# A change to a kernel

A Trainium2 kernel in Tile for eight cores. Each change is traced through the code before it is run; then its result is given, and at the end why.

## The inputs

From the reference program:

~~~python
D_MODEL = 2048
BATCH = 1
SEQ = 256
DEPTH = 1
DEC_BATCH = 1
DEC_SEQ = 256
PAST_LEN = 128
HEAD_DIM = 128
NA_HEADS = 8
GQA_Q_HEADS = 8
GQA_KV_HEADS = 2
GRID_W = 64
NA_ROWS_MAX = 8
NA_COLS = 16
NA_QCOL_BLOCK = 16
NA_KCOL_BLOCK = NA_QCOL_BLOCK + NA_COLS
Q_BLOCK = 128
ROPE_THETA = 10000.0
PLE_DIM = 256
D_FF = -(-8 * D_MODEL // (3 * 256)) * 256
RMS_EPS = 1e-6
NEG_INF = -1e30
NA_WIDTH = NA_HEADS * HEAD_DIM
GQA_Q_WIDTH = GQA_Q_HEADS * HEAD_DIM
GQA_KV_WIDTH = GQA_KV_HEADS * HEAD_DIM
IN_COLS = 3 * NA_WIDTH + GQA_Q_WIDTH + 2 * GQA_KV_WIDTH + 2 * D_MODEL
kernel_name = "hybrid_natten_gqa_sandwich_encoder"
_drawn_inputs = setup_float32
def setup_float32(seed: int = 0) -> dict:
    key = jax.random.key(0)
    ks = jax.random.split(key, 24)
    f32 = jnp.float32
    def w(k, shape, fan_in):
        return jax.random.normal(k, shape, f32) * fan_in ** -0.5
    def gain(k, shape):
        return 1.0 + 0.1 * jax.random.normal(k, shape, f32)
    return {
        "x_prompt": jax.random.normal(ks[0], (BATCH, SEQ, D_MODEL), f32),
        "x_sample": jax.random.normal(ks[1], (DEC_BATCH, DEC_SEQ, D_MODEL), f32),
        "p_prompt": jax.random.normal(ks[2], (DEPTH, BATCH, SEQ, PLE_DIM), f32),
        "p_sample": jax.random.normal(ks[3], (DEPTH, DEC_BATCH, DEC_SEQ, PLE_DIM), f32),
        "g_pre_mix": gain(ks[4], (DEPTH, D_MODEL)),
        "w_in": w(ks[5], (DEPTH, D_MODEL, IN_COLS), D_MODEL),
        "rpb": 0.1 * jax.random.normal(ks[6], (DEPTH, NA_HEADS, 2 * NA_ROWS_MAX - 1, 2 * NA_COLS - 1), f32),
        "g_q": gain(ks[7], (DEPTH, HEAD_DIM)),
        "g_k": gain(ks[8], (DEPTH, HEAD_DIM)),
        "w_branch_a": w(ks[9], (DEPTH, NA_WIDTH, D_MODEL), NA_WIDTH),
        "w_branch_b": w(ks[10], (DEPTH, GQA_Q_WIDTH, D_MODEL), GQA_Q_WIDTH),
        "w_out": w(ks[11], (DEPTH, D_MODEL, D_MODEL), D_MODEL),
        "g_post_mix": gain(ks[12], (DEPTH, D_MODEL)),
        "g_pre_ffn": gain(ks[13], (DEPTH, D_MODEL)),
        "w_ffn_in": w(ks[14], (DEPTH, D_MODEL, 2 * D_FF), D_MODEL),
        "w_ffn_out": w(ks[15], (DEPTH, D_FF, D_MODEL), D_FF),
        "g_post_ffn": gain(ks[16], (DEPTH, D_MODEL)),
        "w_ple": w(ks[17], (DEPTH, PLE_DIM, D_MODEL), PLE_DIM),
        "w_ple_gate": w(ks[18], (DEPTH, D_MODEL, D_MODEL), D_MODEL),
        "g_ple": gain(ks[19], (DEPTH, D_MODEL)),
    }
def setup_float32(seed=0):
    import zlib
    import numpy as np
    out = dict(_drawn_inputs(seed))
    spreads = {}
    factors = {}
    for name, (base, spread) in spreads.items():
        noise = np.random.default_rng([zlib.crc32(name.encode()), seed]).standard_normal(out[name].shape)
        drawn = base * np.exp(spread * noise) if base else spread * noise
        out[name] = __import__('jax').numpy.asarray(drawn.astype(out[name].dtype))
    for name, factor in factors.items():
        out[name] = (out[name] * factor).astype(out[name].dtype)
    return out
def setup_inputs():
    return {k: jnp.asarray(v).astype(jnp.bfloat16) for k, v in setup_float32(0).items()}
~~~

## The kernel

This version passes the check below. Parts that the changes do not touch are left out, as marked.

~~~python
import math
from contextlib import ExitStack, contextmanager
import ml_dtypes
import numpy as np
from concourse import mybir
import concourse.bass as bass
A = mybir.AluOpType
F = mybir.ActivationFunctionType
AX = mybir.AxisListType
BF = mybir.dt.bfloat16
F32 = mybir.dt.float32
G = [list(range(8))]
D = 2048
EPS = 1e-6
SCALE = 1.0 / math.sqrt(128.0)
def input_shard_spec():
    c = ("core_a", "core_b", "hbm")
    spec = {n: (None, None, c) for n in ("w_branch_a", "w_branch_b", "w_out", "w_ffn_out", "w_ple", "w_ple_gate")}
    for n in ("g_post_mix", "g_post_ffn", "g_ple"):
        spec[n] = (None, c)
    return spec
def rope_tables():
    t = np.arange(256)
    inv = 10000.0 ** (-np.arange(0, 64, 2, dtype=np.float32) / 64.0)
    cos, sin = [], []
    for pos in (t // 64, t % 64):
        ang = pos.astype(np.float32)[:, None] * inv[None, :]
        cos += [np.cos(ang), np.cos(ang)]
        sin += [-np.sin(ang), np.sin(ang)]
    return np.concatenate(cos + sin, axis=1).astype(np.float32)
def na_mask():
    qc = (np.arange(128) % 64)[:, None]
    kc = np.arange(64)[None, :]
    cs = np.clip(qc - 8, 0, 48)
    return np.where((kc >= cs) & (kc < cs + 16), 0.0, -1e30).astype(np.float32)
def kernel(tc, ins, outs):
    nc = tc.nc
    pid = nc.partition_id()
    V, S, P, T = nc.vector, nc.scalar, nc.gpsimd, nc.tensor
    SYNC = mybir.DependencyInfo(mybir.DependencyClass.Sync, mybir.DependencyReason.DATA)
# ... lines 41 to 50 left out
    with (
        tc.sbuf_pool(name="wp", bufs=1) as wp,
        tc.sbuf_pool(name="cp", bufs=1) as cp,
        tc.tile_pool(name="dr", bufs=1, space=bass.MemoryType.DRAM) as dr,
# ... lines 55 to 58 left out
    ):
        es = ExitStack()
        tp = ep = es.enter_context(tc.sbuf_pool(name="ep", bufs=2))
        def last_send():
            return next(i for i in reversed(nc.cur_bb.bb.instructions)
                        if i.engine == mybir.EngineType.Pool and "Broadcast" in type(i).__name__)
        def hold(stream):
            tc.hold_ready_signals(G, last_send(), stream=stream)
        def mm():
            return pmm.tile([128, 2, 256], F32, name="mm")
        chain = []
        def wload(out, in_, depth=4, after=None):
            i = nc.sync.dma_start(out=out, in_=in_)
            if len(chain) >= depth:
                tc.add_manual_dep(i.ins, chain[-depth].ins.name, SYNC, reason="throttle")
            if after is not None:
                tc.add_manual_dep(i.ins, after.ins.name, SYNC, reason="throttle")
            chain.append(i)
        es2 = ExitStack()
        es2.enter_context(tc.manual_schedule(engines={mybir.EngineType.PE, mybir.EngineType.DVE, mybir.EngineType.Activation}))
        idb = cp.tile([128, 128], BF, name="idb")
        S.dma_start(out=idb[:], in_=c_idb[:, :])
        grow = cp.tile([32, 128], BF, name="grow")
        S.dma_start(out=grow[0:16, :], in_=ins["g_pre_mix"][0].rearrange("(k p) -> k p", p=128))
        S.dma_start(out=grow[16:32, :], in_=ins["g_pre_ffn"][0].rearrange("(k p) -> k p", p=128))
        idf = cp.tile([128, 128], F32, name="idf")
        P.dma_start(out=idf[:], in_=c_idf[:, :])
        grow2 = cp.tile([4, 128], BF, name="grow2")
        P.dma_start(out=grow2[0:2, :], in_=ins["g_post_mix"][0].rearrange("(k p) -> k p", p=128))
        P.dma_start(out=grow2[2:4, :], in_=ins["g_post_ffn"][0].rearrange("(k p) -> k p", p=128))
        z = ep.tile([7, 128], BF, name="z", bufs=1)
        V.memset(z[:], 0.0)
        def bc_load(name, src, n):
            t = cp.tile([128, n], BF, name=name)
            a = src[0:1, :]
            P.dma_start(out=t[:], in_=bass.AP(a.tensor, a.offset, [[0, 128], [1, n]]))
            return t
        xin = (ins["x_prompt"][0], ins["x_sample"][0])
        xtok = []
        for s in range(2):
            xt_ = wp.tile([128, 2, D], BF, name=f"xtok{s}", tag="ag", bufs=3)
            xtok.append(xt_)
        def xload(s, t):
            wload(xtok[s][:, t, :], xin[s][t * 128:(t + 1) * 128, :])
        wi = ins["w_in"][0]
        def wsl(c0, n):
            return wi[:, bass.ds(c0, n)].rearrange("(k p) n -> p k n", p=128)
        wqkv = wp.tile([128, 16, 768], BF, name="wqkv", tag="wq_fa")
        c1 = wp.tile([128, 16384], BF, name="c1", tag="c1")
# ... lines 108 to 124 left out
        wpl = wp.tile([128, 2, 256], BF, name="wpl")
        gple = cp.tile([128, 256], BF, name="gple")
# ... lines 127 to 129 left out
        r1 = wp.tile([128, 32, 256], BF, name="r1", tag="r1")
# ... lines 131 to 135 left out
        wf = wp.tile([128, 16, 1408], BF, name="wf")
        wfi = ins["w_ffn_in"][0]
        def wf_load(dst, c0, n, k, nk, depth=3, after=None):
            wload(wf[:, k:k + nk, dst:dst + n],
                  wfi[k * 128:(k + nk) * 128, bass.ds(pid * 704 + c0, n)].rearrange("(k p) n -> p k n", p=128), depth, after)
# ... lines 141 to 146 left out
        def wf_load2(k0, k1, after=None):
            for k in range(k0, k1, 2):
                wf_load(256, 256, 256, k, 2, 2, after)
                wf_load(1024, 5632 + 256, 256, k, 2, 2, after)
        wf_load2(0, 4)
        c2 = wp.tile([128, 16384], BF, name="c2", tag="c1")
# ... lines 153 to 155 left out
        wfo = wp.tile([128, 44, 256], BF, name="wfo", tag="r1")
        def wfo_load(after):
            wfov = ins["w_ffn_out"][0].rearrange("(r f) n -> r f n", f=704)
            for j in range(5):
                for h in range(2):
                    wload(wfo[:, j * 8 + 4 * h:j * 8 + 4 * h + 4, :],
                          wfov[4 * h:4 * h + 4, j * 128:(j + 1) * 128, :].rearrange("r p n -> p r n"), 2, after)
            wrest = wfov[:, 640:704, :].rearrange("(m two) p n -> two p m n", two=2)
            for h in range(2):
                wload(wfo[64 * h:64 * h + 64, 40:44, :], wrest[h], 2, after)
            for k in range(0, 16, 4):
                wload(wpg[:, k:k + 4, :], wpgr[:, k:k + 4, :], 2)
        P.dma_start(out=z[:, 48:79], in_=ins["rpb"][0].rearrange("h a b -> (h a) b")[bass.ds(pid * 15 + 4, 7), :])
        ropek = ep.tile([128, 1, 256], F32, name="ropek", bufs=1)
        P.dma_start(out=ropek[:, 0, :], in_=c_rope[bass.ds((pid % 2) * 128, 128), :])
        sel = cp.tile([128, 2], F32, name="sel")
# ... lines 172 to 174 left out
        cb = ep.tile([128, 576], F32, name="cb", bufs=1)
# ... lines 176 to 178 left out
        rep = dr.tile([7, 64, 128], BF, name="rep")
        P.dma_start(out=rep[:], in_=z[:].rearrange("p (o f) -> p o f", o=1).to_broadcast([7, 64, 128]))
        ones = cp.tile([128, 1], BF, name="ones")
        V.memset(ones[:], 1.0)
        mh = cp.tile([128, 2], F32, name="mh")
        P.memset(mh[:], -0.5)
        gT = cp.tile([128, 36], F32, name="gT")
        gpm = cp.tile([128, 2], F32, name="gpm")
        warm = ep.tile([128, 256], BF, name="warm", tag="gtmp")
        V.memset(warm[:], 1.0)
        pw = pst.tile([128, 256], F32, name="st")
        for _ in range(18):
            T.matmul(pw[:], warm[:, 0:128], warm[:], start=True, stop=True)
        pg = ptr.tile([128, 1024], BF, name="tr")
        T.transpose(pg[:, 0:32], grow[:], idb[0:32, 0:32])
        V.tensor_copy(gT[:, 0:32], pg[:, 0:32])
        def post_gains():
            pg = ptr.tile([128, 1024], BF, name="tr")
            T.transpose(pg[:, 0:4], grow2[:], idb[0:4, 0:4])
            V.tensor_copy(gT[:, 32:36], pg[:, 0:4])
            V.tensor_scalar(out=gpm[:], in0=gT[:, 32:34], scalar1=0.5, scalar2=None, op0=A.mult)
        def rstd(dst, ss, n, scale):
            m = tp.tile([128, 2], F32, name="rs_m")
            V.tensor_scalar(out=m[:, 0:n], in0=ss, scalar1=scale, scalar2=EPS, op0=A.mult, op1=A.add)
            return P.tensor_tensor(out=dst, in0=m[:, 0:n], in1=mh[:, 0:n], op=A.pow)
        def bcast(r, name, dt=F32):
            ps = pst.tile([128, 256], F32, name="st")
            for t in range(2):
                T.matmul(ps[:, t * 128:(t + 1) * 128], r[:, t:t + 1].to_broadcast([128, 128]), idf[:], start=True, stop=True)
            o = tp.tile([128, 256], dt, name=name)
            V.tensor_copy(o[:], ps[:])
            return o
        xT = wp.tile([128, 16, 512], BF, name="xT")
        rs0 = cp.tile([128, 4], F32, name="rs0")
        rb0 = [None, None]
        ss4 = [tp.tile([128, 2, 2], F32, name="ss4") for _ in range(2)]
        def x_sq(s, t, hs=(0, 1)):
            for h in hs:
                junk = tp.tile([128, D // 2], BF, name="junk", bufs=1)
                S.activation(out=junk[:], in_=xtok[s][:, t, h * 1024:(h + 1) * 1024], func=F.Square,
                             accum_out=ss4[s][:, h, t:t + 1])
        xps = {}
        def x_tr(s, t):
            xps[s, t] = []
            for h in range(2):
                ps = (ptr, patt)[t].tile([128, 8, 128], BF, name=("tr", "att")[t])
                for k in range(8):
                    kk = h * 8 + k
                    T.transpose(ps[:, k, :], xtok[s][:, t, kk * 128:(kk + 1) * 128], idb[:])
                c = slice((2 * s + t) * 128, (2 * s + t + 1) * 128)
                V.tensor_tensor(out=xgT[:, h * 8:h * 8 + 8, c], in0=ps[:],
                                in1=gT[:, h * 8:h * 8 + 8].rearrange("p (k o) -> p k o", o=1).to_broadcast([128, 8, 128]),
                                op=A.mult)
                xps[s, t].append(ps)
        def x_cp(s, t):
            c = slice((2 * s + t) * 128, (2 * s + t + 1) * 128)
            for h in range(2):
                S.copy(xT[:, h * 8:h * 8 + 8, c], xps[s, t][h][:])
        def x_rs(s):
            ss = tp.tile([128, 2], F32, name="ssx")
            V.tensor_tensor(out=ss[:], in0=ss4[s][:, 0, :], in1=ss4[s][:, 1, :], op=A.add)
            return rstd(rs0[:, 2 * s:2 * s + 2], ss[:], 2, 1.0 / D)
        def rbc(s):
            o = ep.tile([128, 256], F32, name=f"rb0_{s}", bufs=1)
            ps = pst.tile([128, 256], F32, name="st")
            for t in range(2):
                T.matmul(ps[:, t * 128:(t + 1) * 128], rs0[:, 2 * s + t:2 * s + t + 1].to_broadcast([128, 128]), idf[:],
                         start=True, stop=True)
            V.tensor_copy(o[:], ps[:])
            rb0[s] = o
        tg = cp.tile([128, 2, 2, 512], BF, name="tg")
        def b2(ap):
            return ap.rearrange("p (o f) -> p o f", o=1).to_broadcast([128, 2, 256])
        def gate_mm(ps, gi, s, c):
            for k in range(16):
                T.matmul(ps[:, c, :], wg[:, k, gi * 256 + c * 128:gi * 256 + (c + 1) * 128],
                         xgT[:, k, s * 256:(s + 1) * 256], start=(k == 0), stop=(k == 15))
        def gate_t(ps, s, t, h):
            for k in range(8 * h, 8 * h + 8):
                for c in range(2):
                    T.matmul(ps[:, c, t * 128:(t + 1) * 128], wg[:, k, c * 128:(c + 1) * 128],
                             xgT[:, k, (2 * s + t) * 128:(2 * s + t + 1) * 128],
                             start=(k == 0 and c == 0 and t == 0), stop=(k == 15), skip_group_check=True)
        def gate_fin(ps, gi, s):
            t_ = tp.tile([128, 2, 256], BF, name="gtmp")
            V.tensor_tensor(out=t_[:], in0=ps[:], in1=b2(rb0[s][:]), op=A.mult)
            S.activation(out=tg[:, gi, :, s * 256:(s + 1) * 256], in_=t_[:], func=F.Tanh, scale=0.5)
        xsel = ep.tile([128, 16, 128], BF, name="xsel", tag="x4k", bufs=1)
        rsel = ep.tile([128, 2], F32, name="rsel", bufs=1)
        ga0, ga1 = mm(), mm()
        x_sq(0, 0)
        x_tr(0, 0)
# ... lines 271 to 295 left out
        def rope_tab(tab, g, n):
            C, Sn = tab[:, :, 0:128], tab[:, :, 128:256]
            gb = g[:].rearrange("p (o f) -> p o f", o=1).to_broadcast([128, n, 128])
            P.tensor_tensor(out=C, in0=C, in1=gb, op=A.mult)
            for t in range(n):
                sv = Sn[:, t, :].rearrange("p (a b c) -> p a b c", a=2, b=2)
                gv = g[:].rearrange("p (a b c) -> p a b c", a=2, b=2)
                for b in range(2):
                    P.tensor_tensor(out=sv[:, :, b, :], in0=sv[:, :, b, :], in1=gv[:, :, 1 - b, :], op=A.mult)
            return C, Sn
        def norm_rope(src, n, r, C, Sn, out):
            ss = tp.tile([128, 2], F32, name="ssq")
            jk = tp.tile([128, 128], BF, name="jk")
            for t in range(n):
                S.activation(out=jk[:], in_=src[:, t, :], func=F.Square, scale=r[:, t:t + 1], accum_out=ss[:, t:t + 1])
            t1 = tp.tile([128, 2, 128], F32, name="rt1", bufs=1)
            t2 = tp.tile([128, 2, 128], F32, name="rt2", bufs=1)
            V.tensor_tensor(out=t1[:, 0:n], in0=src, in1=C, op=A.mult)
            fac = tp.tile([128, 2], F32, name="fac")
# ... lines 315 to 322 left out
            def fin():
                V.tensor_tensor(out=fac[:, 0:n], in0=fac[:, 0:n], in1=r, op=A.mult)
                for t in range(n):
                    V.tensor_scalar(out=out[:, t, :], in0=t1[:, t, :], scalar1=fac[:, t:t + 1], scalar2=None, op0=A.mult)
# ... lines 327 to 329 left out
        with tc.issue_after(pow_b.ins):
            bt = ep.tile([128, 2, 256], BF, name="bt", bufs=1)
            for h in range(2):
                for t in range(2):
                    src = bass.AP(rep.tensor, rep[:].offset + (3 - 2 * t - h) * 8192 + 63, [[127, 64], [8192, 4], [1, 64]])
                    P.dma_start(out=bt[64 * h:64 * h + 64, t, :].rearrange("p (a b) -> p a b", a=4), in_=src)
        pkv = mm()
        for k in range(16):
            T.matmul(pkv[:, 0, :], xsel[:, k, :], wqkv[:, k, 512:768], start=(k == 0), stop=(k == 15))
        rbc(1)
        gate_fin(ga1, 0, 1)
        kvp = ep.tile([128, 2, 128], BF, name="kvp", bufs=1)
        kn = ep.tile([128, 2, 128], BF, name="kn", tag="at")
        vt = ep.tile([128, 2, 128], BF, name="vt", tag="at")
        rv = ep.tile([128, 1], F32, name="rv", bufs=1)
# ... lines 345 to 351 left out
        with tc.issue_after(pow_k.ins):
            ptok = ep.tile([128, 4, 256], BF, name="ptok", tag="junk", bufs=1)
            for s, n in enumerate(("p_prompt", "p_sample")):
                P.dma_start(out=ptok[:, 2 * s:2 * s + 2, :], in_=ins[n][0, 0].rearrange("(t p) f -> p t f", p=128))
        qk = ep.tile([128, 2, 2, 256], BF, name="qk", bufs=1)
        def qk_mm(ps, s, i, k0, k1):
            for k in range(k0, k1):
                T.matmul(ps[:, i, :], wqkv[:, k, i * 128:(i + 1) * 128], xgT[:, k, s * 256:(s + 1) * 256],
                         start=(k == 0), stop=(k == 15))
        def qk_fin(ps, s):
            V.tensor_tensor(out=qk[:, s, :, :], in0=ps[:], in1=b2(rb0[s][:]), op=A.mult)
        qps = mm()
        qk_mm(qps, 0, 0, 0, 16)
        kfin()
        qk_mm(qps, 0, 1, 0, 16)
        qk_fin(qps, 0)
        qps = mm()
        qk_mm(qps, 1, 0, 0, 16)
        pk = ptr.tile([128, 1024], BF, name="tr")
# ... lines 371 to 374 left out
        kvall = ep.tile([128, 8, 2, 128], BF, name="kvall", tag="x4k", bufs=1)
# ... lines 376 to 378 left out
        kvs = ep.tile([128, 4, 2, 128], BF, name="kvs", bufs=1)
        va = ep.tile([128, 4, 128], BF, name="va", bufs=1)
        qn = ep.tile([128, 4, 128], BF, name="qn", bufs=1)
        qbT = ep.tile([128, 2, 256], BF, name="qbT", bufs=1)
        def vq(s):
            ps = mm()
            for t in range(2):
                tt = 2 * s + t
                for k in range(16):
                    T.matmul(ps[:, t, :], xgT[:, k, tt * 128:(tt + 1) * 128], wqkv[:, k, 256:512],
                             start=(k == 0), stop=(k == 15))
            return ps
        def vq_fin(ps, s):
            for t in range(2):
                S.mul(va[:, 2 * s + t, :], ps[:, t, 0:128], rs0[:, 2 * s + t:2 * s + t + 1])
            norm_rope(ps[:, :, 128:256], 2, rs0[:, 2 * s:2 * s + 2], Cq, Sq, qn[:, 2 * s:2 * s + 2, :])[1]()
        def qtr(s):
            pq = ptr.tile([128, 1024], BF, name="tr")
            for t in range(2):
                T.transpose(pq[:, t * 128:(t + 1) * 128], qn[:, 2 * s + t, :], idb[:])
            V.tensor_copy(qbT[:, s, :], pq[:, 0:256])
        biasm = ep.tile([128, 2, 256], F32, name="biasm", bufs=1)
        def scores(s, kind):
            ps = patt.tile([128, 2, 256], F32, name="att")
# ... lines 403 to 408 left out
            mx = tp.tile([128, 2], F32, name="mx")
            nm = tp.tile([128, 2], F32, name="nm")
            if kind == 0:
                sc = tp.tile([128, 2, 256], F32, name="f512")
# ... lines 413 to 418 left out
            pe = tp.tile([128, 2, 256], BF, name="pe")
            sm = tp.tile([128, 2], F32, name="sm")
# ... lines 421 to 424 left out
        def norm_p(st):
            pe, sm = st
            V.reciprocal(sm[:], sm[:])
            for t in range(2):
                V.tensor_scalar(out=pe[:, t, :], in0=pe[:, t, :], scalar1=sm[:, t:t + 1], scalar2=None, op0=A.mult)
        def p_tr(st):
            pe = st[0]
            pt = ptr.tile([128, 1024], BF, name="tr")
            for kt in range(2):
                for t in range(2):
                    T.transpose(pt[:, kt * 256 + t * 128:kt * 256 + (t + 1) * 128], pe[:, t, kt * 128:(kt + 1) * 128], idb[:])
            pT = tp.tile([128, 2, 256], BF, name="pT")
            V.tensor_copy(pT[:].rearrange("p a b -> p (a b)"), pt[:, 0:512])
            return pT
        STR = ("A", "B")
        def agtile(name):
            return wp.tile([128, 8, 2, 256], BF, name=name, tag="ag", bufs=3)
        atall = [agtile("atall0"), agtile("atall1")]
        def pv(s, kind, pT):
            po = patt.tile([128, 2, 256], F32, name="att")
            for kt in range(2):
                v = va[:, 2 * s + kt, :] if kind == 0 else kvs[:, 2 * s + kt, 1, :]
                T.matmul(po[:, 0, :], v, pT[:, kt, :], start=(kt == 0), stop=(kt == 1))
            at = tp.tile([128, 256], BF, name="at", tag="at")
            S.copy(at[:], po[:, 0, :])
            full = atall[s]
            with tc.collective(replica_groups=G, shared_outs=[full[:, :, kind, :]], sems=1, stream=f"at{s}{kind}") as cc:
                inc = cc.remote_dma_broadcast_einops(full[:, :, kind, :], at[:], remote_sem=cc.sems[0],
                                                     repeat="R p f -> S p R f")
                cc.wait_inc(cc.sems[0], inc, acquire=[full[:, :, kind, :]])
        eT = cp.tile([128, 4, 256], BF, name="eT")
        def e_mm(s):
            pp = ptr.tile([128, 2, 512], BF, name="tr")
            for t in range(2):
                for k in range(2):
                    T.transpose(pp[:, k, t * 128:(t + 1) * 128], ptok[:, 2 * s + t, k * 128:(k + 1) * 128], idb[:])
            pT2 = tp.tile([128, 2, 256], BF, name="pT")
            V.tensor_copy(pT2[:], pp[:, :, 0:256])
            return pT2
        def e_fin(s, pT2):
            ps = mm()
            for t in range(2):
                for k in range(2):
                    T.matmul(ps[:, t, :], pT2[:, k, t * 128:(t + 1) * 128], wpl[:, k, :], start=(k == 0), stop=(k == 1))
            S.copy(eT[:, 2 * s:2 * s + 2, :], ps[:])
        def branch_mm(ps, s, br):
            for c in range(2):
                for r in range(8):
                    T.matmul(ps[:, c, :], wba[:, br * 8 + r, c * 128:(c + 1) * 128], atall[s][:, r, br, :],
                             start=(r == 0), stop=(r == 7))
# ... lines 475 to 487 left out
        vq_fin(vps, 1)
        gb = mm()
        gate_mm(gb, 1, 0, 0)
        pv(0, 0, pT)
# ... lines 492 to 500 left out
        gate_fin(gb, 1, 0)
        gb = mm()
        gate_mm(gb, 1, 1, 0)
        gq1 = scores(1, 1)
        pT = p_tr(gq0)
        norm_p(gq1)
        pe0 = e_mm(0)
        psA = mm()
        branch_mm(psA, 0, 0)
        pv(0, 1, pT)
# ... lines 511 to 517 left out
        pre = ep.tile([128, 1], BF, name="pre", bufs=1)
# ... lines 519 to 521 left out
        pre2 = lp.tile([128, 1], BF, name="pre2", bufs=1)
        eg = lp.tile([128, 4, 256], BF, name="eg", bufs=1)
        hloc = lp.tile([128, 2, 512], F32, name="hloc", bufs=1)
        mmc = [0]
        def mm5():
            mmc[0] += 1
            if mmc[0] % 5 in (2, 4):
                return patt.tile([128, 2, 256], F32, name="att")
            return mm()
        def hook(hooks, key):
            if key in hooks:
                hooks[key]()
        mall = []
        for s in range(2):
# ... lines 536 to 543 left out
            u = tp.tile([128, 2, 256], F32, name="f512")
            V.scalar_tensor_tensor(out=u[:], in0=tg[:, 0, :, ts], scalar=1.0, in1=ps[:], op0=A.add, op1=A.mult)
            m2 = tp.tile([128, 2, 256], BF, name="m2")
            with tc.collective(replica_groups=G, shared_outs=[full[:]], sems=2, stream=f"m{s}") as cc:
                for c in range(2):
# ... lines 549 to 552 left out
                    u2 = tp.tile([128, 256], F32, name="u2", tag="gs", bufs=2)
# ... lines 554 to 560 left out
        def bk(ap, n):
            return ap.rearrange("p (o f) -> p o f", o=1).to_broadcast([128, n, 256])
        def send(cc, i, dst, src):
            inc = cc.remote_dma_broadcast_einops(dst, src, remote_sem=cc.sems[i], repeat="R p f -> S p R f")
            cc.wait_inc(cc.sems[i], inc, acquire=[dst])
        class Stat:
            def __init__(self, s, name, scale=1.0 / D):
                self.s, self.name, self.scale = s, name, scale
            def mm(self, sq, cc=None, sem=0):
                ps = pst.tile([128, 256], F32, name="st")
                for t in range(2):
                    for c in range(2):
                        T.matmul(ps[:, t:t + 1], sq[:, c, t * 128:(t + 1) * 128], ones[:], start=(c == 0), stop=(c == 1))
                o = tp.tile([128, 2], F32, name="stl")
                self.cp = V.tensor_copy(o[:], ps[:, 0:2])
                if cc is None:
                    self.send(o)
                else:
                    send(cc, sem, self.rec[:], o[:])
            def alloc(self):
                self.rec = tp.tile([128, 8, 2], F32, name="strec", bufs=4)
            def send(self, o):
                self.alloc()
                with tc.collective(replica_groups=G, shared_outs=[self.rec[:]], sems=1, stream="s" + STR[self.s]) as cc:
                    send(cc, 0, self.rec[:], o[:])
            def red(self):
                sm = tp.tile([128, 2], F32, name="stsum")
                V.reduce_sum(sm[:], self.rec[:].rearrange("p r t -> p t r"), axis=AX.X)
                self.r = tp.tile([128, 2], F32, name="str")
                self.pow = rstd(self.r[:], sm[:], 2, self.scale)
            def bc(self):
                ps = ptr.tile([128, 512], F32, name="tr")[:, 0:256]
                for t in range(2):
                    T.matmul(ps[:, t * 128:(t + 1) * 128], self.r[:, t:t + 1].to_broadcast([128, 128]), idf[:],
                             start=True, stop=True)
                return ps
        class Sandwich:
            def __init__(self, s, gcol, sqs, name):
                self.s, self.gcol, self.sqs, self.name = s, gcol, sqs, name
                self.pay = tp.tile([128, 2, 256], BF, name="pay")
                self.sq = tp.tile([128, 2, 256], BF, name="sq")
                self.full = agtile(f"{name}all{s}")
                self.st = Stat(s, name)
            def sqc(self, ps, c):
                self.mmps = ps
                S.activation(out=self.sq[:, c, :], in_=ps[:, 0, :], func=F.Square, scale=self.sqs)
            def pay_c(self, c):
                if self.name == "mix" and self.s and c:
                    S.mul(self.pay[:, c, :], self.mmps[:, 0, :], self.gcol[:, c:c + 1])
                else:
                    V.tensor_scalar(out=self.pay[:, c, :], in0=self.mmps[:, 0, :], scalar1=self.gcol[:, c:c + 1], scalar2=None,
                                    op0=A.mult)
                send(self.cc, c, self.full[:, :, c, :], self.pay[:, c, :])
            def c0(self, ps):
                self.sqc(ps, 0)
                self.st.alloc()
                self.cm = tc.collective(replica_groups=G, shared_outs=[self.full[:], self.st.rec[:]], sems=3, stream=f"x{self.s}")
                self.cc = self.cm.__enter__()
                self.pay_c(0)
                if self.name == "mix" and self.s == 0:
                    hold("x1")
            def c1(self, ps):
                self.sqc(ps, 1)
            def stat_mm(self):
                self.st.mm(self.sq, self.cc, 2)
                self.pay_c(1)
                self.cm.__exit__(None, None, None)
                if self.name == "mix":
                    for n in (("sA", "f0", "g0"), ("sB", "f1", "g1"))[self.s]:
                        hold(n)
                if self.name == "y" and self.s == 1:
                    hold("z")
            def red(self):
                self.st.red()
            def bc(self):
                self.ps = self.st.bc()
                self.rbb = tp.tile([128, 256], BF, name="rbb")
                V.tensor_copy(self.rbb[:], self.ps)
            def views(self, c, r0, n, t=None):
                t0, nt = (0, 256) if t is None else (t * 128, 128)
                ts = slice(self.s * 256 + t0, self.s * 256 + t0 + nt)
                return (self.full[:, r0:r0 + n, c, t0:t0 + nt],
                        xT[:, :, ts].rearrange("p (r c) f -> p r c f", c=2)[:, r0:r0 + n, c, :])
            def cmul(self, c, r0, n, t=None):
                fv, xv = self.views(c, r0, n, t)
                rb = self.rbb[:] if t is None else self.rbb[:, t * 128:(t + 1) * 128]
                V.tensor_tensor(out=fv, in0=fv, in1=rb.rearrange("p (o f) -> p o f", o=1).to_broadcast([128, n, rb.shape[-1]]),
                                op=A.mult)
            def cadd(self, c, r0, n, t=None):
                fv, xv = self.views(c, r0, n, t)
                V.tensor_tensor(out=xv, in0=xv, in1=fv, op=A.add)
            def chunk(self, c, r0, n, par=1):
                self.cmul(c, r0, n)
                self.cadd(c, r0, n)
                self.cg(c, r0, n, par)
            def cg(self, c, r0, n, par=1):
                fv, xv = self.views(c, r0, n)
                if self.name == "mix":
                    for i in range(n):
                        k = 2 * (r0 + i) + c
                        if i % 2 == par:
                            V.tensor_scalar(out=fv[:, i, :], in0=xv[:, i, :], scalar1=gT[:, 16 + k:17 + k], scalar2=None,
                                            op0=A.mult)
                        else:
                            S.mul(fv[:, i, :], xv[:, i, :], gT[:, 16 + k:17 + k])
            def local(self):
                ts = slice(self.s * 256, (self.s + 1) * 256)
                yg = tp.tile([128, 2, 256], F32, name="yg")
                V.tensor_tensor(out=yg[:], in0=self.pay[:], in1=bk(self.ps, 2), op=A.mult)
                self.last = V.tensor_tensor(out=hloc[:, :, ts], in0=hloc[:, :, ts], in1=yg[:], op=A.add)
        KSEQ = list(range(0, 16, 2)) + list(range(1, 16, 2))
        def sq_h(s):
            sq = tp.tile([128, 2, 256], BF, name="sq")
            S.activation(out=sq[:], in_=hloc[:, :, s * 256:(s + 1) * 256], func=F.Square)
            return sq
        def wout(s, sw, hooks):
            for c in range(2):
                ps = mm5()
                for i, k in enumerate(KSEQ):
                    hook(hooks, (c, i))
                    T.matmul(ps[:, 0, :], wo[:, k, c * 128:(c + 1) * 128], mall[s][:, k // 2, k % 2, :],
                             start=(i == 0), stop=(i == 15))
                (sw.c0, sw.c1)[c](ps)
        sa = Sandwich(0, gpm, 0.5, "mix")
        wout(0, sa, {})
        sb = Sandwich(1, gpm, 0.5, "mix")
        wout(1, sb, {(0, 5): lambda: (sa.stat_mm(), wf_load2(4, 16, sa.st.cp), sa.red()),
                         (1, 8): lambda: sa.bc()})
        sa.cmul(0, 0, 1)
        sa.cmul(0, 1, 1)
        sa.cadd(0, 0, 1)
        sa.cadd(0, 1, 1)
        sa.cg(0, 0, 1, 0)
        sa.cg(0, 1, 1)
        sa.cmul(0, 2, 2)
        sb.stat_mm()
        sa.cadd(0, 2, 2)
        sa.cmul(0, 4, 4)
        sa.cg(0, 2, 2)
        sa.cadd(0, 4, 4)
        sa.cmul(1, 0, 4)
        sa.cg(0, 4, 4)
        sa.cadd(1, 0, 4)
        sb.red()
        sa.cmul(1, 4, 4)
        sa.cg(1, 0, 4)
        sa.cadd(1, 4, 4)
        sa.cg(1, 4, 4)
        sa.local()
        for k in range(0, 16, 8):
            wf_load(512, 512, 192, k, 8, 3)
        for k in range(0, 16, 8):
            wf_load(1280, 5632 + 512, 128, k, 8, 3)
            wf_load(704, 5632 + 640, 64, k, 8, 3)
        wfo_load(sa.last)
        sqa = sq_h(0)
        r2 = [Stat(0, "r2"), Stat(1, "r2")]
        r2b = [None, None]
        def r2_bc(s):
            ps = r2[s].bc()
            r2b[s] = tp.tile([128, 256], F32, name="r2b")
            V.tensor_copy(r2b[s][:], ps)
        fall = []
        def ffn_in(s, sw, hooks):
            def rhs(k):
                return sw.full[:, k // 2, k % 2, :]
            fa = fB if s else wp.tile([128, 44, 256], BF, name="fall0", tag="wq_fa")[:]
            fr = tp.tile([64, 8, 256], BF, name="fr", bufs=1)
            fall.append(fa)
            fl = tp.tile([128, 5, 256], BF, name="fl", bufs=1)
            fs = tp.tile([64, 256], BF, name="fs", bufs=1)
            def lhs(gu, j, k):
                return wf[:, k, gu * 768 + j * 128:gu * 768 + (j + 1) * 128]
            def evac(cc, j, psg, psu, dst, n):
                gs = tp.tile([128, 256], BF, name="gs")
                V.tensor_tensor(out=gs[0:n], in0=psg, in1=r2b[s][0:n], op=A.mult)
                sl = tp.tile([128, 256], BF, name="sl")
                S.activation(out=sl[0:n], in_=gs[0:n], func=F.Silu)
                us = tp.tile([128, 256], BF, name="us")
                V.tensor_tensor(out=us[0:n], in0=psu, in1=r2b[s][0:n], op=A.mult)
                V.tensor_tensor(out=dst, in0=sl[0:n], in1=us[0:n], op=A.mult)
                if j < 5:
                    send(cc, j % 2 if j < 2 else j - 2, fa[:, j * 8:(j + 1) * 8, :], fl[:, j, :])
                else:
                    send(cc, 3, fr[:], fs[:])
            def evj(cc, j):
                evac(cc, j, pss[j][:, 0, :], pss[j][:, 1, :], fl[:, j, :], 128)
            def jmm(j, gu):
                if gu == 0:
                    pss.append(mm5())
                for k in range(16):
                    T.matmul(pss[j][:, gu, :], lhs(gu, j, k), rhs(k), start=(k == 0), stop=(k == 15))
            pss = [mm5(), mm5()]
            for i, k in enumerate(KSEQ):
                hook(hooks, ("k", i))
                for j in range(2):
                    for gu in range(2):
                        T.matmul(pss[j][:, gu, :], lhs(gu, j, k), rhs(k), start=(i == 0 and gu == 0), stop=(i == 15),
                                 skip_group_check=True)
            hook(hooks, "pair")
            jmm(2, 0)
            jmm(2, 1)
            hook(hooks, "2b")
            with tc.collective(replica_groups=G, shared_outs=[fa[:, 0:16, :]], sems=2, stream=f"f{s}") as cc:
                evj(cc, 0)
                hook(hooks, "e0")
                evj(cc, 1)
            hook(hooks, "e1")
            jmm(3, 0)
            hook(hooks, "3a")
            jmm(3, 1)
            hook(hooks, "3b")
            with tc.collective(replica_groups=G, shared_outs=[fa[:, 16:40, :], fr[:]], sems=4, stream=f"g{s}") as cc:
                evj(cc, 2)
                jmm(4, 0)
                evj(cc, 3)
                hook(hooks, "4a")
                jmm(4, 1)
                hook(hooks, "4b")
                ps = mm5()
                for k in range(16):
                    T.matmul(ps[:, 0, :], wf[:, k, 640:768], rhs(k), start=(k == 0), stop=(k == 15))
                evj(cc, 4)
                evac(cc, 5, ps[0:64, 0, :], ps[64:128, 0, :], fs[:], 64)
            hook(hooks, "end")
            frv = fr[:].rearrange("p (m two) f -> p two m f", two=2)
            def rest():
                for h in range(2):
                    V.tensor_copy(fa[64 * h:64 * h + 64, 40:44, :], frv[:, h, :, :])
            return rest
        sqb = []
        hooks = {("k", 12): lambda: sb.bc(),
                 ("k", 14): lambda: (r2[0].mm(sqa), sb.chunk(0, 0, 4)),
                 "pair": lambda: (r2[0].red(), sb.chunk(0, 4, 4), sb.chunk(1, 0, 4)),
                 "2b": lambda: r2_bc(0),
                 "e0": lambda: (sb.local(), sqb.append(sq_h(1))),
                 "3b": lambda: r2[1].mm(sqb[0]),
                 "4a": lambda: sb.chunk(1, 4, 4),
                 "4b": lambda: r2[1].red()}
        rest0 = ffn_in(0, sa, hooks)
        P.tensor_tensor(out=eg[:], in0=eT[:], in1=bk(gple[:], 4), op=A.mult)
        rest1 = ffn_in(1, sb, {("k", 8): lambda: r2_bc(1), "e1": rest0})
        S.activation(out=pre2[:], in_=ones[:], func=F.Sigmoid)
        def ffn_out(s, sw, hooks):
            for c in range(2):
                ps = mm5()
                for kt in range(44):
                    hook(hooks, (c, kt))
                    T.matmul(ps[:, 0, :], wfo[:, kt, c * 128:(c + 1) * 128], fall[s][:, kt, :], start=(kt == 0), stop=(kt == 43))
                (sw.c0, sw.c1)[c](ps)
        ya = Sandwich(0, gT[:, 34:36], 1.0, "y")
        ffn_out(0, ya, {(0, 38): rest1})
        def h_y():
            ya.bc()
            ya.chunk(0, 0, 4)
            ya.chunk(0, 4, 4)
        def h_y1():
            ya.chunk(1, 0, 4)
            ya.chunk(1, 4, 4)
        yb = Sandwich(1, gT[:, 34:36], 1.0, "y")
        ffn_out(1, yb, {(0, 5): lambda: (ya.stat_mm(), ya.red()), (0, 28): h_y, (1, 2): h_y1})
        yb.stat_mm()
        yb.red()
        class Ple:
            def __init__(self, s, ps):
                self.s = s
                self.ps = ps
            def mm(self, i0, n, ts=(0, 1)):
                s = self.s
                for i in range(i0, i0 + n):
                    k = KSEQ[i]
                    for t in ts:
                        T.matmul(self.ps[t][:, 0, :], xT[:, k, s * 256 + t * 128:s * 256 + (t + 1) * 128], wpg[:, k, :],
                                 start=(i == 0), stop=(i == 15))
            def alloc(self):
                s = self.s
                self.th = tp.tile([128, 2, 256], BF, name="th", tag="pay")
                self.z = tp.tile([128, 2, 256], BF, name="z", tag="sq")
                self.zg = tp.tile([128, 2, 256], BF, name="zg", tag="m2")
                self.o = tp.tile([128, 2], F32, name="stl")
                self.rec = tp.tile([128, 2, 8], F32, name="strec", bufs=4)
                self.sm = tp.tile([128, 2], F32, name="stsum")
                self.r = tp.tile([128, 2], F32, name="str")
                self.dg = tp.tile([128, 2, 128], BF, name="dg")
                self.full = agtile(f"oall{s}")
                fl = self.full[:].rearrange("p r c f -> p (r c f)")
                self.fo = fl.rearrange("p (t q f) -> p t q f", t=2, q=4)
                self.foR = fl.rearrange("p (t r f) -> p t r f", t=2, r=8)
            def sig(self, t):
                S.activation(out=self.th[:, t, :], in_=self.ps[t][:, 0, :], func=F.Sigmoid)
            def zmul(self, t, e=None):
                (e or V).tensor_tensor(out=self.z[:, t], in0=self.th[:, t], in1=eT[:, 2 * self.s + t], op=A.mult)
            def zgmul(self, e, t):
                e.tensor_tensor(out=self.zg[:, t], in0=self.th[:, t], in1=eg[:, 2 * self.s + t, :], op=A.mult)
            def ssq(self, t, e):
                jk = tp.tile([128, 256], BF, name="jk2", tag="sl")
                if e is S:
                    S.activation(out=jk[:], in_=self.z[:, t, :], func=F.Square, accum_out=self.o[:, t:t + 1])
                else:
                    V.scalar_tensor_tensor(out=jk[:], in0=self.z[:, t, :], scalar=1.0, in1=self.z[:, t, :], op0=A.mult,
                                           op1=A.mult, accum_out=self.o[:, t:t + 1])
            def send_stat(self, t):
                sem = cc.sems[4 * self.s + 2 * t]
                inc = cc.remote_dma_broadcast_einops(self.rec[:, t, :], self.o[:, t:t + 1], remote_sem=sem,
                                                     repeat="R p f -> S p (R f)")
                cc.wait_inc(sem, inc, acquire=[self.rec[:, t, :]])
            def send_z(self, t):
                src = self.zg if self.s else self.th
                send(cc, 4 * self.s + 2 * t + 1, self.foR[:, t], src[:, t, :])
            def red(self, t, e):
                sm = self.sm[:, t:t + 1]
                if e is S:
                    jk = tp.tile([128, 8], F32, name="stjk")
                    S.activation(out=jk[:], in_=self.rec[:, t, :], func=F.Copy, scale=1.0 / D, bias=EPS / 8, accum_out=sm)
                else:
                    m = tp.tile([128, 2], F32, name="rs_m")
                    V.reduce_sum(m[:, 0:1], self.rec[:, t, :], axis=AX.X)
                    V.tensor_scalar(out=sm, in0=m[:, 0:1], scalar1=1.0 / D, scalar2=EPS, op0=A.mult, op1=A.add)
                P.tensor_tensor(out=self.r[:, t:t + 1], in0=sm, in1=mh[:, 0:1], op=A.pow)
            def own(self):
                s = self.s
                xo = tp.tile([128, 2, 256], BF, name="xo", tag="yg")
                P.tensor_copy(xo[:], xT[:, bass.ds(pid * 2, 2), s * 256:(s + 1) * 256])
                ps = ptr.tile([128, 2, 256], F32, name="tr")
                for t in range(2):
                    for c in range(2):
                        T.matmul(ps[:, t, c * 128:(c + 1) * 128], xo[:, c, t * 128:(t + 1) * 128], idb[:],
                                 start=(t == 0 and c == 0), stop=False, skip_group_check=True)
                self.ht = ps
            def of(self, t):
                T.matmul(self.ht[:, t, :], self.dg[:, t, :], self.zg[:, t, :], start=False, stop=True, skip_group_check=True)
                S.copy(self.th[:, t, :], self.ht[:, t, :])
            def store_g(self, t):
                nc.sync.dma_start(out=outs[self.s][0, t * 128:(t + 1) * 128, :].rearrange("p (q f) -> p q f", q=4), in_=self.fo[:, t])
            def diag1(self, e, t):
                if e is S:
                    S.mul(self.dg[:, t, :], idb[:], self.r[:, t:t + 1])
                else:
                    V.tensor_scalar(out=self.dg[:, t, :], in0=idb[:], scalar1=self.r[:, t:t + 1], scalar2=None, op0=A.mult)
            def htr(self, t, q):
                s = self.s
                kind = next(banks)
                if kind == "a":
                    ps = patt.tile([128, 512], F32, name="att")
                elif kind == "t":
                    ps = ptr.tile([128, 512], F32, name="tr")
                else:
                    ps = pmm.tile([128, 512], F32, name="mm")
                for k in range(4):
                    T.matmul(ps[:, k * 128:(k + 1) * 128], xT[:, q * 4 + k, s * 256 + t * 128:s * 256 + (t + 1) * 128], idb[:],
                             start=(k == 0), stop=False, skip_group_check=True)
                return ps
            def fin(self, t, q, ps, e):
                T.matmul(ps[:], self.dg[:, t, :], self.fo[:, t, q, :], start=False, stop=True, skip_group_check=True)
                dst = fout[:, t, q * 512:(q + 1) * 512]
                if e is S:
                    S.copy(dst, ps[:])
                else:
                    V.tensor_copy(dst, ps[:])
            def store(self, t, c0=0, n=2048):
                nc.sync.dma_start(out=outs[self.s][0, t * 128:(t + 1) * 128, c0:c0 + n], in_=fout[:, t, c0:c0 + n])
        banks = iter("attm" "mmta")
        fout = c2[:, 0:4096].rearrange("p (t f) -> p t f", t=2)
        @contextmanager
        def pq():
            last = next(i for i in reversed(nc.cur_bb.bb.instructions) if i.engine == mybir.EngineType.Pool)
            with tc.issue_after(last):
                yield
        pa = Ple(0, [mm(), mm()])
        pb = Ple(1, [mm(), patt.tile([128, 2, 256], F32, name="att")])
        pa.alloc()
        pb.alloc()
        un = ((0, 0, 4), (0, 4, 4), (1, 0, 4), (1, 4, 4))
        def pbm(u, t):
            c, r0, n = un[u]
            pb.mm(8 * c + r0, n, (t,))
        with tc.collective(replica_groups=G, shared_outs=[pa.full[:], pa.rec[:], pb.full[:], pb.rec[:]], sems=8, stream="z") as cc:
            pa.mm(0, 16, (0,))
            pa.own()
            pa.sig(0)
            pa.zmul(0)
            pa.ssq(0, S)
            with tc.issue_after(yb.st.pow.ins):
                pa.zgmul(P, 0)
            with pq():
                pa.send_stat(0)
            pa.mm(0, 2, (1,))
            yb.bc()
            pa.mm(2, 14, (1,))
            yb.cmul(*un[0], 0)
            yb.cmul(*un[1], 0)
            yb.cadd(*un[0], 0)
            pbm(0, 0)
            with pq():
                pa.red(0, S)
            pa.sig(1)
            pa.diag1(S, 0)
            yb.cadd(*un[1], 0)
            pbm(1, 0)
            pa.zmul(1)
            yb.cmul(*un[2], 0)
            with pq():
                pa.zgmul(P, 1)
            pa.ssq(1, S)
            pa.of(0)
            yb.cmul(*un[3], 0)
            yb.cadd(*un[2], 0)
            pbm(2, 0)
            with pq():
                pa.send_stat(1)
            with pq():
                pa.send_z(0)
            yb.cadd(*un[3], 0)
            pbm(3, 0)
            yb.cmul(*un[0], 1)
            yb.cmul(*un[1], 1)
            yb.cadd(*un[0], 1)
            pbm(0, 1)
            with pq():
                pa.red(1, S)
            pa.diag1(S, 1)
            pb.sig(0)
            yb.cmul(*un[2], 1)
            yb.cadd(*un[1], 1)
            pbm(1, 1)
            pb.zmul(0)
            pb.ssq(0, S)
            with pq():
                pb.zgmul(P, 0)
            yb.cmul(*un[3], 1)
            yb.cadd(*un[2], 1)
            pbm(2, 1)
            pa.of(1)
            with pq():
                pa.send_z(1)
            with pq():
                pb.send_stat(0)
            with pq():
                pb.send_z(0)
            yb.cadd(*un[3], 1)
            pbm(3, 1)
            pb.sig(1)
            with pq():
                pb.red(0, S)
            pb.zmul(1)
            pb.ssq(1, V)
            pb.zgmul(V, 1)
            with pq():
                pb.send_stat(1)
            with pq():
                pb.send_z(1)
            pb.diag1(S, 0)
        pa.store_g(0)
        pa.store_g(1)
        tl = [pb.htr(0, q) for q in range(4)]
        for q in range(4):
            pb.fin(0, q, tl[q], (V, S)[q % 2])
        pb.store(0)
        with pq():
            pb.red(1, V)
        pb.diag1(V, 1)
        tl = [pb.htr(1, q) for q in range(4)]
        for q in range(4):
            pb.fin(1, q, tl[q], (V, S)[q % 2])
            if q % 2:
                pb.store(1, (q - 1) * 512, 1024)
        es2.close()
        es.close()
~~~

## The check

Each version is built for the chip and then run in the instruction-level simulator with its race detector on. The run must end, and the outputs must be finite and agree with the reference within bounds. A version can fail by a data race, a semaphore race, a deadlock, NaN or inf, wrong values, a read of memory that it has not written, or a refusal by the build. The simulator fills memory that was never written with NaN and refuses most reads of bytes that still belong to an earlier tile. Tile gives a tile its slot at its first write; tiles of one tag take their slots in the order in which the code first writes them, while other ready work may be reordered; a deadlock over slots is found when the kernel is built.

## Change 1, to the kernel above

~~~diff
--- before.py
+++ after.py
@@ -819,8 +819,6 @@
             ya.chunk(1, 4, 4)
         yb = Sandwich(1, gT[:, 34:36], 1.0, "y")
         ffn_out(1, yb, {(0, 5): lambda: (ya.stat_mm(), ya.red()), (0, 28): h_y, (1, 2): h_y1})
-        yb.stat_mm()
-        yb.red()
         class Ple:
             def __init__(self, s, ps):
                 self.s = s
@@ -928,6 +926,9 @@
                 yield
         pa = Ple(0, [mm(), mm()])
         pb = Ple(1, [mm(), patt.tile([128, 2, 256], F32, name="att")])
+        pa.mm(0, 5, (0,))
+        yb.stat_mm()
+        yb.red()
         pa.alloc()
         pb.alloc()
         un = ((0, 0, 4), (0, 4, 4), (1, 0, 4), (1, 4, 4))
@@ -935,7 +936,7 @@
             c, r0, n = un[u]
             pb.mm(8 * c + r0, n, (t,))
         with tc.collective(replica_groups=G, shared_outs=[pa.full[:], pa.rec[:], pb.full[:], pb.rec[:]], sems=8, stream="z") as cc:
-            pa.mm(0, 16, (0,))
+            pa.mm(5, 11, (0,))
             pa.own()
             pa.sig(0)
             pa.zmul(0)
@@ -980,6 +981,7 @@
                 pa.red(1, S)
             pa.diag1(S, 1)
             pb.sig(0)
+            pa.of(1)
             yb.cmul(*un[2], 1)
             yb.cadd(*un[1], 1)
             pbm(1, 1)
@@ -990,7 +992,6 @@
             yb.cmul(*un[3], 1)
             yb.cadd(*un[2], 1)
             pbm(2, 1)
-            pa.of(1)
             with pq():
                 pa.send_z(1)
             with pq():
~~~

### Trace

1. The hunks in order.
 - Hunk 1 removes `yb.stat_mm()` and `yb.red()` from directly after `ffn_out(1, yb, ...)`.
 - Hunk 2 adds `pa.mm(0, 5, (0,))`, then `yb.stat_mm()`, `yb.red()`, after both `Ple` objects are made and before `pa.alloc()`. It touches, among others, PSUM tags "mm" and "st", tags "stl", "strec", "pay", "sq", and stream "x1".
 - Hunk 3 changes `pa.mm(0, 16, (0,))` to `pa.mm(5, 11, (0,))`.
 - Hunks 4 and 5 move `pa.of(1)` from after `pbm(2, 1)` to after `pb.sig(0)`. It touches `ht`, `dg[:, 1]`, `zg[:, 1]`, `th[:, 1]`.

2. Accumulation indices. `pa.mm(0, 5, (0,))` covers i = 0..4, k = 0, 2, 4, 6, 8, with `start` at i = 0. `pa.mm(5, 11, (0,))` covers i = 5..15, k = 10, 12, 14, 1, ..., 15, with `stop` at i = 15. Sixteen terms, each once, so the sum is whole.

3. Do the early matmuls read finished `xT`? They read stream 0 columns 0..127, k even up to 8. `h_y` issues `ya.chunk(0, 0, 4)` and `(0, 4, 4)` at (0, 28); c = 0 gives k = 0, 2, ..., 14. `h_y1` gives the odd k at (1, 2). Both precede in code, and Tile tracks the read after write. Closed.

4. Does the open group suffer from the matmuls put inside it? `yb.stat_mm()` calls `Stat.mm`, whose `ps = pst.tile(...)` is another PSUM tile; two live tiles never share a bank. A start there clears only its own bank. `pa.ps[0]` is a `mm()` tile with only [:, 0, :] used, and its group is alone. Closed.

5. PSUM slots. The old order had `stat_mm` and `pay_c(1)` read `mmps` (the last `mm5()` tile of `ffn_out(1)`) before `pa.ps[0]` was first written. Now `pa.ps[0]` is written first. Can it need the slot of `mmps`, whose last reader `pay_c(1)` is later on the manually ordered DVE? The pool's `bufs` stand in lines 55 to 58, left out.

6. Count the tags through `mmc`. Each `mm5` takes "att" when the count mod 5 is 2 or 4. The calls: `wout` 2 + 2 = 4. Whether the `m` loop calls `mm5` is in lines 536 to 543 and 549 to 552, left out; two cases are taken, four calls or none. `ffn_in` calls it 2 + 1 + 1 + 1 + 1 = 6 per stream, 12 in all. `ffn_out` gives 4. With the four, the total is 24, and the last call has 24 mod 5 = 4, an "att" tile; call 23 (mod 3) is "mm". Without them it is 20, mod 0, an "mm" tile, and call 19 is "att".

7. Slot consequence. If call 24 is the last and "att", `pa.ps[0]` needs an "mm" slot; call 23's tile has its last read in `pay_c(0)`, issued in `c0`, well before. If call 20 is "mm", `pa.ps[0]` needs a second "mm" slot. `ga0, ga1 = mm(), mm()` are both allocated before `pkv`, and ga1 is finished by `gate_fin(ga1, 0, 1)` after `pkv` is written, so more than one slot exists. The previous "mm" tile (call 18 in that case, mod 3) is read in `ya.c1` or earlier and is dead. Either way a free slot exists for `pa.ps[0]`. `pa.ps[1]` and `pb` tiles are first written after `stat_mm`. Closed.

8. SBUF tags. `th` (tag "pay"), `z` ("sq"), `o` ("stl"), `rec` ("strec") come from `pa.alloc()`, still after `yb.red()`. "strec" has four slots and its order is unchanged. Nothing in `Ple.__init__` allocates SBUF.

9. Collectives. Stream "x1" is opened in `c0` and closed by `self.cm.__exit__` in `stat_mm`, still before `with tc.collective(... stream="z")`. `hold("z")` in `stat_mm` still follows the x1 broadcasts, and `last_send()` finds the `pay_c(1)` send. The new PE matmuls lie inside the open x1 collective, as `ffn_out` matmuls already did. The remote data waits on DVE: `yb.red` reads `rec` after `cc.wait_inc`; no send depends on those matmuls. Closed.

10. `yb.st.pow` is still set by `yb.red()` before `tc.issue_after(yb.st.pow.ins)`. The name holds.

11. Moved `pa.of(1)`: it reads `dg[:, 1]`, written by `pa.diag1(S, 1)` two lines earlier, and `zg[:, 1]`, written by `pa.zgmul(P, 1)` long before. On PE it now precedes `pbm(1, 1)`; `pa.diag1(S, 1)` waits on `pa.red(1, S)`, whose `rec[:, 1]` was sent by `pa.send_stat(1)` earlier. Does any cycle form? That send needs `pa.ssq(1, S)`, earlier on Activation, and no later `pbm`. None.

12. `pa.of(1)` against `ht`: `own()` set only the first start; the of(1) matmul adds to [:, 1, :] as before. Its `S.copy` to `th[:, 1]` follows `zgmul(P, 1)` and `zmul(1)`, which read `th[:, 1]` earlier in code. `pa.send_z(1)` still follows. The `S.copy` now precedes `pb.ssq(0, S)`; DVE's `pb.zmul(0)` needs only `pb.sig(0)`. No cycle.

13. Weighing: the riskiest new access is the first write of `pa.ps[0]` ahead of `pay_c(1)`; by step 7 a slot is free for it in either case, subject to unseen pool sizes. Everything else keeps its writers and waits. The forecast is a pass.

Verdict before the run: it passes the check (chance of passing: 83 in 100).

### Result

The version passed the check.

## Why change 1 passed

A near version read memory that it had not written, or went out of bounds:

~~~text
concourse.bass_interp.WorkerFailure: Worker process crashed during simulation: 1 (exit code 1), 2 (exit code 1), 3 (exit code 1), 4 (exit code 1), 5 (exit code 1), 6 (exit code 1), 7 (exit code 1), 8 (exit code 1)
Worker 1 raised RuntimeError: Attempt to read data for sbuf tensor dg_2173 (id: 233) accessed memory that's potentially conflicting with
- pT_977 (line 436, id: 114)
(The other workers' errors are in this exception's `raised`, and on stderr.)
~~~

From that version to this one:

~~~diff
--- before.py
+++ after.py
@@ -978,9 +978,9 @@
             yb.cadd(*un[0], 1)
             pbm(0, 1)
-            pa.of(1)
             with pq():
                 pa.red(1, S)
             pa.diag1(S, 1)
             pb.sig(0)
+            pa.of(1)
             yb.cmul(*un[2], 1)
             yb.cadd(*un[1], 1)
~~~

The move of `pa.of(1)` could most easily have broken. That call multiplies by `self.dg[:, t, :]` with t = 1, and the only writer of that half for stream 0 is `pa.diag1(S, 1)`, through `S.mul(self.dg[:, t, :], idb[:], self.r[:, t:t + 1])`. In the passing version `pa.diag1(S, 1)` and `pb.sig(0)` stand before `pa.of(1)`, so Tile orders the matmul after the write.

The near version's shown hunk has `pa.of(1)` before `pa.red(1, S)` and `pa.diag1(S, 1)`. A dependency follows code order, so that read had no writer of its half to wait for. The message names the pair: a read of `dg_2173` over bytes still marked as `pT_977`. `pa.diag1(S, 0)` had written only half 0. The deciding rule, that most reads of bytes still belonging to an earlier tile are refused, this one among them, is the stated check and the message.

The split sum also holds: i = 0..4 and then i = 5..15 give one `start`, one `stop` and sixteen terms; `yb.stat_mm()` writes its own PSUM tile in between. The collective of stream "x1" still closes in `stat_mm` before "z" opens.

On a chip. No chip run of this version is shown, and a pass in the simulator leaves that open.

The trace in hindsight. The forecast was right. Step 11 decided it: it names `pa.diag1(S, 1)` as the writer of `dg[:, 1]` ahead of the moved read.

Step 7 is false where it says of call 18 that it "is read in `ya.c1` or earlier": in that branch call 18 is `ya`'s c = 1 tile, whose last read is `pay_c(1)` inside `ya.stat_mm()`, later than `ya.c1`, though still before the new matmuls.

Step 9's "no send depends on those matmuls" holds only for the data of the x1 sends: PE is ordered by hand, and the matmuls of `Stat.mm` in `yb.stat_mm()` stand behind the new ones, so the stat send waits for them too. No cycle follows, because the new matmuls need `xT` chunks of `ya`, whose sends come earlier, `wpg`, whose loads come earlier in code, and the free "mm" slot of step 7.

Steps 5 to 7 rest on left-out pool sizes and `mm5` calls; the build settles that doubt.

To carry over. When a matmul is moved earlier, check that the instruction writing each slice of its operand still precedes it in code, slice by slice: a write to one half of a tile does not cover the other.
